# A change to a kernel

A Trainium2 kernel in Tile for eight cores. Each change is traced through the code before it is run; then its result is given, and at the end why.

## The inputs

From the reference program:

~~~python
D_MODEL = 2048
BATCH = 1
SEQ = 256
DEPTH = 1
CHUNK = 64
EPS = 1e-6
A_WIDTH = D_MODEL
A_GROUPS = 8
A_GROUP_W = A_WIDTH // A_GROUPS
A_BLOCK = 128
B_HEAD_DIM = 128
B_HEADS = D_MODEL // B_HEAD_DIM
KV_LATENT = D_MODEL // 4
IDX_HEADS = D_MODEL // 128
IDX_DIM = 64
TOPK_MAX = 256
Q_BLOCK = 128
D_FF = ((8 * D_MODEL + 3 * 256 - 1) // (3 * 256)) * 256
SPLIT_SIZES = (2 * A_WIDTH, B_HEADS * B_HEAD_DIM, KV_LATENT, IDX_HEADS * IDX_DIM, IDX_DIM, IDX_HEADS, 2 * D_MODEL)
N_IN = 2 * A_WIDTH + B_HEADS * B_HEAD_DIM + KV_LATENT + IDX_HEADS * IDX_DIM + IDX_DIM + IDX_HEADS + 2 * D_MODEL
kernel_name = "hybrid_gmlp_dsa_block"
_first_inputs = setup_float32
_narrow_inputs = setup_float32
~~~

The reference program's inputs, by name, type and shape, before any split over the cores:

~~~text
x: bfloat16 [1, 256, 2048]
norm1_g: bfloat16 [1, 2048]
w_in: bfloat16 [1, 2048, 11856]
a_ln_g: bfloat16 [1, 2048]
a_ln_b: bfloat16 [1, 2048]
a_w_s: bfloat16 [1, 8, 128, 128]
a_b_s: bfloat16 [1, 8, 128]
kv_norm_g: bfloat16 [1, 512]
w_uk: bfloat16 [1, 512, 16, 128]
w_uv: bfloat16 [1, 512, 16, 128]
w_oa: bfloat16 [1, 2048, 2048]
w_ob: bfloat16 [1, 2048, 2048]
w_out: bfloat16 [1, 2048, 2048]
norm2_g: bfloat16 [1, 2048]
w_ff_gate: bfloat16 [1, 2048, 5632]
w_ff_up: bfloat16 [1, 2048, 5632]
w_ff_down: bfloat16 [1, 5632, 2048]
final_g: bfloat16 [2048]
~~~

## The kernel

This version passes the check below. Parts that the changes do not touch are left out, as marked.

~~~python
import numpy as np
import concourse.bass as bass
import concourse.tile as tile
from concourse import mybir
BF = mybir.dt.bfloat16
F32 = mybir.dt.float32
ACT = mybir.ActivationFunctionType
ALU = mybir.AluOpType
AX = mybir.AxisListType
PEE = mybir.EngineType.PE
PLE = mybir.EngineType.Pool
SPE = mybir.EngineType.SP
C8 = ("core_a", "core_b", "hbm")
NEG = -1.0e30
GONE = -3.0e38
G = [list(range(8))]
EPS = 1e-6
def input_shard_spec():
    return {
        "a_ln_g": (None, C8),
        "a_ln_b": (None, C8),
        "a_w_s": (None, C8, None, None),
# ... lines 23 to 43 left out
    key = np.arange(256) // 64
# ... lines 45 to 49 left out
def kernel(tc, ins, outs):
# ... lines 51 to 61 left out
    ):
        ea = ap.tile([128, 2, 2048], BF, name="ea")
        eb = ap.tile([128, 2, 8, 256], BF, name="eb")
        ec = ap.tile([128, 2, 8, 256], BF, name="ec")
        ed = ap.tile([128, 2, 8, 256], BF, name="ed")
        qi = cp.tile([128, 8, 32], F32, name="qi")
        kT = cp.tile([128, 8, 32], F32, name="kT")
        cT = cp.tile([128, 8, 128], BF, name="cT")
        vsa = cp.tile([128, 8, 2, 2], F32, name="vsa")
        bias = cp.tile([128, 2, 256], BF, name="bias")
        s_all9 = cp.tile([128, 9, 4], F32, name="s_all")
        hst9 = cp.tile([128, 9, 2], F32, name="hst")
        s_all, hst = s_all9[:, 0:8], hst9[:, 0:8]
        css = cp.tile([128, 8, 1], F32, name="css")
        pk_all = cp.tile([80, 8, 32], F32, name="pk_all")
        c_part = cp.tile([128, 4, 2, 128], BF, name="c_part")
# ... lines 78 to 81 left out
def _body(tc, nc, ins, out, cc, cp, wp, ap, tp, pp, shared, c_part, s_all9, hst9, t_d, adm_d):
    V, S, PE, GP, SY = nc.vector, nc.scalar, nc.tensor, nc.gpsimd, nc.sync
    ea, eb, ec, ed, qi, kT, cT, vsa, bias, hst, s_all, css, pk_all = shared
    c_all = ec[:, 0].rearrange("p r t -> p (r t)")[:, 0:1024].rearrange("p (r t) -> p r t", r=8)
    x = ins["x"]
    wv = ins["w_in"][0].rearrange("(k p) n -> p k n", p=128)
    SYNC = mybir.DependencyInfo(mybir.DependencyClass.Sync, mybir.DependencyReason.DATA)
    sems = list(cc.sems)
    def exch(dst, src, pat, kind="repeat", **kw):
        sem = sems.pop(0)
        kw[kind] = pat
        inc = cc.remote_dma_broadcast_einops(dst, src, remote_sem=sem, **kw)
        cc.wait_inc(sem, inc, acquire=[dst])
    def gather(dst, src):
        exch(dst, src, "R p t -> S p R t")
    paced = []
    pace = [4]
    gate_on = None
    SCALE = 128.0 ** -0.5
    def ld(out, in_):
        d = SY.dma_start(out=out, in_=in_)
        if len(paced) >= pace[0]:
            tc.add_manual_dep(d.ins, paced[-pace[0]].ins.name, SYNC, reason="pace")
        elif gate_on is not None:
            tc.add_manual_dep(d.ins, gate_on.ins.name, SYNC, reason="behind the exchange")
        paced.append(d)
    w_g = wp.tile([128, 16, 704], BF, name="w_g")
    w_up = wp.tile([128, 16, 704], BF, name="w_up")
    xn = w_up[:].rearrange("p k n -> p (k n)")[:, 0:4096].rearrange("p (a d) -> p a d", a=2)
    xr = x[0].rearrange("(a p) d -> p a d", p=128)
    tblb = cp.tile([128, 256], BF, name="tblb")
    identb = tblb[:, 0:128]
    g1n = cp.tile([16, 128], BF, name="g1n")
    w_v = wp.tile([128, 16, 256], BF, name="w_v", tag="wbig", bufs=5)
    def x_chunk(c):
        SY.dma_start(out=xn[:, :, c * 512 : (c + 1) * 512], in_=xr[:, :, c * 512 : (c + 1) * 512])
    x_chunk(0)
    S.dma_start(out=g1n[:], in_=ins["norm1_g"][0].rearrange("(k p) -> k p", p=128))
    SY.dma_start(out=tblb[:], in_=t_d[:, :])
# ... lines 121 to 128 left out
    tiny = cp.tile([128, 1], F32, name="tiny")
    V.memset(tiny[:], 0.0)
    S.activation(out=tiny[:], in_=tiny[:], func=ACT.Gelu_apprx_tanh)
    pid = SY.partition_id()
    vpid = V.partition_id()
    w_kw = wp.tile([128, 2, 80], BF, name="w_kw")
    w_qi = wp.tile([128, 16, 128], BF, name="w_qi", tag="t4", bufs=2)
    w_ck = wp.tile([128, 2, 512], BF, name="w_ck", tag="t4", bufs=2)
    def halves(t, src, n=4):
        w = t.shape[1] // n
        for i in range(n):
            ld(t[:, i * w : (i + 1) * w, :], src[:, i * w : (i + 1) * w])
    def big(name):
        return wp.tile([128, 16, 256], BF, name=name, tag="wbig", bufs=5)
    def wbig(name, off):
        t = big(name)
        halves(t, wv[:, :, bass.ds(pid * 256 + off, 256)])
        return t
    def wsq(name, key):
        t = big(name)
        halves(t, ins[key][0].rearrange("(k p) n -> p k n", p=128))
        return t
    for c in range(4):
        ld(w_v[:, c * 4 : c * 4 + 4, :], wv[:, c * 4 : c * 4 + 4, bass.ds(pid * 256 + 2048, 256)])
        if c == 0:
            x_chunk(3)
    halves(w_qi, wv[:, :, bass.ds(pid * 128 + 6656, 128)])
    ld(w_kw[:], wv[:, bass.ds(pid * 2, 2), slice(7680, 7760)])
    ld(w_ck[:], wv[:, bass.ds(pid * 2, 2), slice(6144, 6656)])
    w_q = big("w_q")
    small = cp.tile([8, 128], BF, name="small")
    wsn = cp.tile([128, 128], BF, name="wsn")
    adm = cp.tile([32, 256], F32, name="adm_s")
    lng = cp.tile([128, 256], BF, name="lng")
    lnb = cp.tile([128, 256], BF, name="lnb")
    bs = cp.tile([128, 128], BF, name="bs")
    for c in range(4):
        ld(w_q[:, c * 4 : c * 4 + 4, :], wv[:, c * 4 : c * 4 + 4, bass.ds(pid * 256 + 4096, 256)])
        if c == 0:
            SY.dma_start(out=small[0:4, :], in_=ins["kv_norm_g"][0].rearrange("(a p) -> a p", p=128))
        elif c == 1:
            SY.dma_start(out=small[4:6, :], in_=ins["norm2_g"][0].rearrange("(a p) -> a p", p=128))
        elif c == 2:
            SY.dma_start(out=wsn[:], in_=ins["a_w_s"][0, 0])
        else:
            SY.dma_start(out=adm[:], in_=adm_d[bass.ds(pid, 1), :, :].rearrange("a p k -> (a p) k"))
    identf_t = cp.tile([128, 224], F32, name="identf")
    identf = identf_t[:, 0:128]
    esel = identf_t[:, 128:160]
    hmask = identf_t[:, 160:224].rearrange("p (r h) -> p r h", r=4)
    onesf = cp.tile([128, 128], F32, name="onesf")
    V.memset(onesf[:], 1.0)
    onesw = cp.tile([128, 128], BF, name="onesw")
    V.memset(onesw[:], 1.0)
    onesb = onesw[:, 0:1]
    mhalf = cp.tile([128, 4], F32, name="mhalf")
    V.memset(mhalf[:], -0.5)
    GP.tensor_copy(out=identf_t[:], in_=tblb[:, 0:224])
    def acc(shape, name):
        return pp.tile(shape, F32, name=name, tag="acc", bufs=4)
    def ptr(shape, name, dt=BF):
        return pp.tile(shape, dt, name=name, tag="tr", bufs=2)
    def psm(shape, name, dt=F32):
        return pp.tile(shape, dt, name=name, tag="sm", bufs=2)
    def t1k(shape, name, dt=F32):
        return tp.tile(shape, dt, name=name, tag="t1k", bufs=6)
    def rsqrt_mean(dst, src):
        GP.tensor_tensor(out=dst, in0=src, in1=mhalf[:, 0 : src.shape[-1]], op=ALU.pow)
    def rsqrt(dst, src, scale):
        n = src.shape[-1]
        t = tp.tile([src.shape[0], n], F32, name="rs_t")
        V.tensor_scalar(out=t[:], in0=src, scalar1=scale, scalar2=EPS, op0=ALU.mult, op1=ALU.add)
        GP.tensor_tensor(out=dst, in0=t[:], in1=mhalf[0 : src.shape[0], 0:n], op=ALU.pow)
    def bcast_d(nat, on_act=False):
        d = t1k([128, 2, 128], "bc_d")
        for a in range(2):
            if on_act:
                S.activation(out=d[:, a, :], in_=identf, func=ACT.Copy, scale=nat[:, a : a + 1])
            else:
                V.tensor_scalar(out=d[:, a, :], in0=identf, scalar1=nat[:, a : a + 1], scalar2=None, op0=ALU.mult)
        return d
    def bcast_hl(nat):
        hi = tp.tile([128, 2], BF, name="bc_h")
        V.tensor_copy(out=hi[:], in_=nat[:])
        hl = tp.tile([128, 2, 2], F32, name="bc_hl")
        V.tensor_copy(out=hl[:, 0], in_=hi[:])
        V.tensor_tensor(out=hl[:, 1], in0=nat[:], in1=hi[:], op=ALU.subtract)
        d = t1k([128, 2, 2, 128], "bc_e", BF)
        for i in range(2):
            for a in range(2):
                V.tensor_scalar(out=d[:, i, a, :], in0=identb, scalar1=hl[:, i, a : a + 1], scalar2=None, op0=ALU.mult)
        return d
    def bcast_hl_mm(d, name, on_act=False):
        ps = psm([128, 2, 128], "bc_ps")
        for i in range(2):
            PE.matmul(ps[:].rearrange("p a t -> p (a t)"), onesw[:], d[:, i].rearrange("p a t -> p (a t)"), start=(i == 0), stop=(i == 1))
        r = cp.tile([128, 2, 128], F32, name=name)
        (S.copy if on_act else V.tensor_copy)(out=r[:], in_=ps[:])
        return r
    def bcast_mm(d, name, on_act=False):
        ps = psm([128, 2, 128], "bc_ps")
        PE.matmul(ps[:].rearrange("p a t -> p (a t)"), onesf[:], d[:].rearrange("p a t -> p (a t)"), start=True, stop=True)
        r = cp.tile([128, 2, 128], F32, name=name)
        (S.copy if on_act else V.tensor_copy)(out=r[:], in_=ps[:])
        return r
    pwarm = acc([128, 512], "pwarm")
    def warm(n):
        for _ in range(n):
            PE.matmul(pwarm[:], zeros[:, 0:128], zeros, start=True, stop=True)
    warm(5)
    PE.matmul(pwarm[:, 0:256], zeros[:, 0:128], zeros[:, 0:256], start=True, stop=True)
    pg1 = ptr([128, 16], "pg1")
    PE.transpose(pg1[:], g1n[:], identb[0:16, 0:16])
    g1f = cp.tile([128, 16], F32, name="g1f")
    V.tensor_copy(out=g1f[:], in_=pg1[:])
    xh = ap.tile([128, 16, 256], BF, name="xh")
    xl = eb[:].rearrange("p a r t -> p (a r) t")
    junk = tp.tile([128, 256], BF, name="junk", bufs=1)
    pq = acc([128, 256], "pq")
    pqv = pq[:].rearrange("p (s a t) -> p s a t", s=8, a=2)
    def qi_mm(src, k, start, stop):
        PE.matmul(pqv, w_qi[:, k, :], src[:, k, :].rearrange("p (a s t) -> p s a t", a=2, s=8), start=start, stop=stop)
    vg = cp.tile([128, 2, 256], F32, name="vg", tag="C2", bufs=1)
    vst = cp.tile([128, 2, 2], F32, name="vst")
    ss = cp.tile([128, 2], F32, name="ss")
    rsx = cp.tile([128, 2], F32, name="rsx")
    pts = []
    pvs = [acc([128, 256], "pv") for _ in range(2)]
    def lo(k):
        V.scalar_tensor_tensor(out=xl[:, k, :], in0=pts[k // 4][:, k % 4, :], scalar=g1f[:, k : k + 1], in1=xh[:, k, :], op0=ALU.mult, op1=ALU.subtract)
    def v_mm(c):
        for tt in range(2):
            for k in range(c * 4, c * 4 + 4):
                PE.matmul(pvs[tt][:], xh[:, k, tt * 128 : (tt + 1) * 128], w_v[:, k, :], start=(k == 0), stop=(k == 15))
# ... lines 263 to 281 left out
    for tt in range(2):
        S.activation(out=ed[:, 0].rearrange("p r t -> p (r t)"), in_=xn[:, tt, :], func=ACT.Square, accum_out=ss[:, tt : tt + 1])
    rs_t = tp.tile([128, 2], F32, name="rs_t")
    V.tensor_scalar(out=rs_t[:], in0=ss[:], scalar1=1.0 / 2048, scalar2=EPS, op0=ALU.mult, op1=ALU.add)
    rsqrt_mean(rsx[:], rs_t[:])
    xc = tp.tile([128, 2, 2, 256], BF, name="xc", tag="gu")
    V.tensor_copy(out=xc[:, 0], in_=xh[:, bass.ds(vpid * 2, 2), :])
    V.tensor_copy(out=xc[:, 1], in_=xl[:, bass.ds(vpid * 2, 2), :])
# ... lines 290 to 310 left out
    for tt in range(2):
        S.activation(out=vg[:, tt, :], in_=pvs[tt][:], func=ACT.Gelu_apprx_tanh, scale=rsx[:, tt : tt + 1], accum_out=vst[:, 0, tt : tt + 1])
    for tt in range(2):
        S.activation(out=ed[:, 0, 0, :], in_=vg[:, tt, :], func=ACT.Square, accum_out=vst[:, 1, tt : tt + 1])
    kT_own = cp.tile([128, 32], F32, name="kT_own")
    V.tensor_reduce(out=kT_own[0:64, :], in_=pk_all[0:64].rearrange("p r t -> p t r"), axis=AX.X, op=ALU.add)
    k_copy = V.tensor_copy(out=kT_own[64:128, :], in_=kT_own[0:64, :])
    qi_own = t1k([128, 8, 32], "qi_own")
    V.tensor_copy(out=qi_own[:].rearrange("p s t -> p (s t)"), in_=pq[:])
# ... lines 320 to 323 left out
    wix = cp.tile([16, 4, 32], F32, name="wix")
    V.tensor_reduce(out=wix[:, 0, :], in_=pk_all[64:80].rearrange("p r t -> p t r"), axis=AX.X, op=ALU.add)
    V.tensor_copy(out=wix[:, 1:4, :], in_=wix[:, 0:1, :].to_broadcast([16, 3, 32]))
    xo = cp.tile([128, 2, 256], BF, name="xo")
    V.tensor_copy(out=xo[:], in_=xn[:, :, bass.ds(vpid * 256, 256)])
    qT = cp.tile([128, 2, 256], BF, name="qT")
    pqq = acc([128, 2, 256], "pqq")
    def q_mm(n, ks):
        for k in ks:
            PE.matmul(pqq[:, n, :], w_q[:, k, n * 128 : (n + 1) * 128], xh[:, k, :], start=(k == 0), stop=(k == 15))
    q_mm(0, range(16))
    rxf = rxb[:].rearrange("p a t -> p (a t)")
    nsr = cp.tile([128, 2], F32, name="nsr")
    V.tensor_scalar(out=nsr[:], in0=rsx[:], scalar1=-SCALE, scalar2=None, op0=ALU.mult)
    psr = cp.tile([128, 2], F32, name="psr")
    V.tensor_scalar(out=psr[:], in0=rsx[:], scalar1=SCALE, scalar2=None, op0=ALU.mult)
    rxc = cp.tile([128, 128], F32, name="rxc")
    V.tensor_copy(out=rxc[:], in_=rxf[:, bass.ds((vpid % 2) * 128, 128)])
    gt = [cp.tile([128, 2, 256], BF, name=f"g{nm}") for nm in "ab"]
    pgt = [None, None]
    def gate_mm(i, n, ks=range(16)):
        if n == 0 and ks[0] == 0:
            pgt[i] = acc([128, 2, 256], "pg")
        w = (w_ga, w_gb)[i]
        for k in ks:
            PE.matmul(pgt[i][:, n, :], w[:, k, n * 128 : (n + 1) * 128], xh[:, k, :], start=(k == 0), stop=(k == 15))
    def gate_act(i):
        gs = tp.tile([128, 2, 256], F32, name="gu")
        V.tensor_tensor(out=gs[:], in0=pgt[i][:], in1=rxf.unsqueeze(1).to_broadcast([128, 2, 256]), op=ALU.mult)
        th = tp.tile([128, 2, 256], BF, name="th", bufs=1)
        S.activation(out=th[:], in_=gs[:], func=ACT.Tanh, scale=0.5)
        V.tensor_scalar(out=gt[i][:], in0=th[:], scalar1=0.5, scalar2=0.5, op0=ALU.mult, op1=ALU.add)
    psm_w = psm([128, 16], "psm_w")
    PE.matmul(psm_w[:], wix[:].rearrange("p r t -> p (r t)"), identf[0:16, 0:16], start=True, stop=True)
    kTs = cp.tile([128, 2, 8, 16], F32, name="kTs")
    V.tensor_tensor(
# ... lines 360 to 364 left out
    wm = cp.tile([128, 4, 16], F32, name="wm")
    V.tensor_tensor(out=wm[:], in0=hmask, in1=psm_w[:].unsqueeze(1).to_broadcast([128, 4, 16]), op=ALU.mult)
    wrt = cp.tile([128, 4], F32, name="wrt")
    V.tensor_reduce(out=wrt[:], in_=wm[:], axis=AX.X, op=ALU.add)
    pws = ptr([128, 128], "pws")
    PE.transpose(pws[:], wsn[:], identb)
    psml = ptr([128, 8], "psml")
    PE.transpose(psml[:, 0:6], small[0:6, :], identb[0:6, 0:6])
    wsT = cp.tile([128, 128], BF, name="wsT")
    S.copy(out=wsT[:], in_=pws[:])
    GP.memset(wsT[64:128, 0:64], 0.0)
    kvg = cp.tile([128, 6], F32, name="kvg")
    S.copy(out=kvg[:], in_=psml[:, 0:6])
    rl = None
    for hh2 in range(2):
        for half in range(2):
            pl = (acc if rl is None or hh2 == 0 else psm)([128, 256], "pl")
            pr = slice(hh2 * 64, (hh2 + 1) * 64)
            PE.matmul(pl[:], qi[pr, half * 4 : (half + 1) * 4, :].rearrange("p r t -> p (r t)"), kTs[pr].rearrange("p a r t -> p (a r t)"), start=True, stop=True)
            rt = half * 2 + hh2
            if rt == 3:
                pcr = ptr([128, 128], "pcr", F32)
                for r in range(8):
                    PE.matmul(pcr[:], identb, c_all[:, r, :], start=(r == 0), stop=(r == 7))
                c_own = cp.tile([128, 128], BF, name="c_own")
                c_done = V.tensor_tensor(out=c_own[:], in0=pcr[:], in1=rxc[:], op=ALU.mult)
                gather(cT[:], c_own[:])
            rn = tp.tile([128, 256], F32, name="rl", bufs=2)
            if rl is None:
                V.tensor_scalar(out=rn[:], in0=pl[:], scalar1=0.0, scalar2=wrt[:, rt : rt + 1], op0=ALU.max, op1=ALU.mult)
            else:
                re_ = t1k([128, 256], "re_")
                S.activation(out=re_[:], in_=pl[:], func=ACT.Relu)
                V.scalar_tensor_tensor(out=rn[:], in0=re_[:], scalar=wrt[:, rt : rt + 1], in1=rl[:], op0=ALU.mult, op1=ALU.add)
            rl = rn
    w_u = big("w_u")
    uw = wv[:, :, bass.ds(pid * 256, 256)]
    gate_on = pk_copy
    paced.clear()
    halves(w_u[:, 0:8, :], uw[:, 0:8], 2)
    gate_on = k_copy
    paced.clear()
    halves(w_u[:, 8:16, :], uw[:, 8:16], 2)
    w_uk = wp.tile([128, 4, 2, 128], BF, name="w_uk")
    ld(w_uk[:], ins["w_uk"][0].rearrange("(k p) h d -> p k h d", p=128))
    w_uv = wp.tile([128, 4, 256], BF, name="w_uv")
    SY.dma_start(out=lng[:], in_=ins["a_ln_g"][0:1, :].to_broadcast([128, 256]))
    ld(w_uv[:], ins["w_uv"][0].rearrange("(k p) h d -> p k (h d)", p=128))
    SY.dma_start(out=lnb[:], in_=ins["a_ln_b"][0:1, :].to_broadcast([128, 256]))
    w_ga = big("w_ga")
    gav = wv[:, :, bass.ds(pid * 256 + 7760, 256)]
    SY.dma_start(out=bs[:], in_=ins["a_b_s"][0, 0:1, :].to_broadcast([128, 128]))
    gate_on = c_done
    paced.clear()
    halves(w_ga, gav)
    w_gb = wbig("w_gb", 9808)
    w_oa = wsq("w_oa_s", "w_oa")
    w_ob = big("w_ob_s")
    obv = ins["w_ob"][0].rearrange("(k p) n -> p k n", p=128)
    halves(w_ob[:, 0:4], obv[:, 0:4], 1)
    q_mm(1, range(16))
    def topk(n, between=None):
        nonlocal sc, tk
        for i in range(n):
            m8 = tp.tile([32, 8], F32, name="m8")
            tk = V.max(out=m8[:], in_=sc[:])
            if i == 0 and between is not None:
                between()
            sn = tp.tile([32, 256], F32, name="sn")
            V.match_replace(out=sn[:], in_to_replace=m8[:], in_values=sc[:], imm_value=GONE)
            sc = sn
    tk = None
    sc = cp.tile([32, 256], F32, name="sc")
    pu = acc([128, 2, 256], "pu")
    for n in range(2):
        for k in range(16):
            PE.matmul(pu[:, n, :], w_u[:, k, n * 128 : (n + 1) * 128], xh[:, k, :], start=(k == 0), stop=(k == 15))
            if n == 0 and k == 0:
                psc = psm([32, 256], "psc")
                PE.matmul(psc[:], esel, rl[:], start=True, stop=True)
                c_sq = cp.tile([128, 128], BF, name="c_sq")
                S.activation(out=c_sq[:], in_=c_own[:], func=ACT.Square)
                pcs = psm([128, 1], "pcs")
                PE.matmul(pcs[:], c_sq[:], onesb, start=True, stop=True)
                css_own = cp.tile([128, 1], F32, name="css_own")
                S.copy(out=css_own[:], in_=pcs[:])
                gather(css[:], css_own[:])
                S.copy(out=qT[:], in_=pqq[:])
                V.tensor_tensor(out=sc[:], in0=psc[:], in1=adm[:], op=ALU.add)
                vs4 = cp.tile([128, 4], F32, name="vs4")
                topk(1, lambda: V.tensor_reduce(out=vs4[:], in_=vsa[:].rearrange("p r a s -> p (a s) r"), axis=AX.X, op=ALU.add))
    mv = cp.tile([128, 4], F32, name="mv")
    GP.tensor_scalar(out=mv[:], in0=vs4[:], scalar1=1.0 / 2048, scalar2=None, op0=ALU.mult)
    msq = cp.tile([128, 2], F32, name="msq")
    GP.tensor_tensor(out=msq[:], in0=mv[:, 0:2], in1=mv[:, 0:2], op=ALU.mult)
    var = cp.tile([128, 2], F32, name="var")
    GP.tensor_tensor(out=var[:], in0=mv[:, 2:4], in1=msq[:], op=ALU.subtract)
    vare = cp.tile([128, 2], F32, name="vare")
    GP.tensor_scalar(out=vare[:], in0=var[:], scalar1=0.0, scalar2=EPS, op0=ALU.max, op1=ALU.add)
    rsv = cp.tile([128, 2], F32, name="rsv")
    GP.tensor_tensor(out=rsv[:], in0=vare[:], in1=mhalf[:, 0:2], op=ALU.pow)
    mr = cp.tile([128, 2], F32, name="mr")
    GP.tensor_tensor(out=mr[:], in0=mv[:, 0:2], in1=rsv[:], op=ALU.mult)
    nmv = cp.tile([128, 2], F32, name="nmv")
    GP.tensor_scalar(out=nmv[:], in0=mr[:], scalar1=-1.0, scalar2=None, op0=ALU.mult)
    cTf = cT[:].rearrange("p (k a) t -> p k (a t)", a=2)
    cg = ec[:, 1, 4:8, :]
    for k in range(4):
        S.activation(out=cg[:, k, :], in_=cTf[:, k, :], func=ACT.Copy, scale=kvg[:, k : k + 1])
    vn = cp.tile([128, 2, 256], BF, name="vn")
    us = tp.tile([128, 2, 256], F32, name="gu")
    v1s = []
    for tt in range(2):
        v1 = t1k([128, 256], "v1", BF)
        S.activation(out=v1[:], in_=vg[:, tt, :], func=ACT.Identity, scale=rsv[:, tt : tt + 1], bias=nmv[:, tt : tt + 1])
        v1s.append(v1)
    uc = tp.tile([128, 2, 256], F32, name="gu")
    S.copy(out=uc[:], in_=pu[:])
    gate_mm(0, 0, range(8))
    pkh = acc([128, 2, 256], "pkh")
# ... lines 485 to 492 left out
    csum = cp.tile([128, 2], F32, name="csum")
    topk(1, lambda: V.tensor_reduce(out=csum[:], in_=css[:].rearrange("p (k a) s -> p a (k s)", a=2), axis=AX.X, op=ALU.add))
    rsc = cp.tile([128, 2], F32, name="rsc")
    cse = cp.tile([128, 2], F32, name="cse")
    GP.tensor_scalar(out=cse[:], in0=csum[:], scalar1=1.0 / 512, scalar2=EPS, op0=ALU.mult, op1=ALU.add)
    rsqrt_mean(rsc[:], cse[:])
    for tt in range(2):
        v2 = t1k([128, 256], "v2", BF)
        GP.tensor_tensor(out=v2[:], in0=v1s[tt][:], in1=lng[:], op=ALU.mult)
        GP.tensor_tensor(out=vn[:, tt, :], in0=v2[:], in1=lnb[:], op=ALU.add)
    GP.tensor_tensor(out=us[:], in0=uc[:], in1=rxf.unsqueeze(1).to_broadcast([128, 2, 256]), op=ALU.mult)
    rcd = bcast_d(rsc, on_act=True)
    rcb = bcast_mm(rcd, "rcb", on_act=True)
    vh = cp.tile([128, 2, 256], BF, name="vh")
    uT = cp.tile([128, 2, 256], F32, name="uT", tag="D2", bufs=1)
    topk(2)
    for a in range(2):
        S.activation(out=vh[:, a, :], in_=pvh[:, a, :], func=ACT.Copy, scale=rsc[:, a : a + 1])
    S.activation(out=uT[:], in_=us[:], func=ACT.Gelu_apprx_tanh)
    S.activation(out=tiny[:], in_=tiny[:], func=ACT.Exp)
    gate_mm(0, 0, range(8, 16))
    topk(1)
    w_gu = wp.tile([128, 16, 128], BF, name="w_gu", tag="t4", bufs=2)
    b0 = cp.tile([32, 256], F32, name="b0")
    gate_on = V.tensor_scalar(out=b0[:], in0=sc[:], scalar1=-2.0e38, scalar2=NEG, op0=ALU.is_gt, op1=ALU.mult)
    paced.clear()
    halves(w_ob[:, 4:16], obv[:, 4:16], 3)
    w_out = big("w_out_s")
    outv = ins["w_out"][0].rearrange("(k p) n -> p k n", p=128)
    halves(w_out[:, 0:4], outv[:, 0:4], 1)
    gv = ins["w_ff_gate"][0].rearrange("(k p) n -> p k n", p=128)
    uv_ = ins["w_ff_up"][0].rearrange("(k p) n -> p k n", p=128)
    b_own = cp.tile([32, 256], BF, name="b_own")
    V.tensor_tensor(out=b_own[:], in0=b0[:], in1=adm[:], op=ALU.add)
    exch(bias[:], b_own[:], "R (a t) s -> S (R t) a s", sizes={"a": 2})
    khT = cp.tile([128, 2, 256], BF, name="khT")
    V.tensor_tensor(out=khT[:], in0=pkh[:], in1=rcb[:].rearrange("p a t -> p (a t)").unsqueeze(1).to_broadcast([128, 2, 256]), op=ALU.mult)
    ya_own = cp.tile([128, 512], BF, name="ya_own")
    gate_mm(0, 1, range(8))
    psv = ptr([128, 2, 2, 128], "psv", F32)
    for n in range(2):
        for tt in range(2):
            PE.matmul(psv[:, n, tt, :], vn[:, tt, n * 128 : (n + 1) * 128], wsT[:], start=True, stop=True)
    sv = cp.tile([128, 4, 128], F32, name="sv", tag="B2", bufs=1)
    V.tensor_tensor(out=sv[:], in0=psv[:].rearrange("p n a t -> p (n a) t"), in1=bs[:].unsqueeze(1).to_broadcast([128, 4, 128]), op=ALU.add)
    gate_mm(0, 1, range(8, 12))
    pats, sms, pes, pbs = [], [], [], []
    sbs = wp.tile([128, 2, 2, 256], F32, name="sbs", tag="t4", bufs=2)
    for tt in range(2):
        nk = 128 * (tt + 1)
        pat = acc([128, 2, 256], "pat")
        for h in range(2):
            PE.matmul(pat[:, h, 0:nk], qT[:, h, tt * 128 : (tt + 1) * 128], khT[:, h, 0:nk], start=True, stop=True)
        pats.append(pat)
    for tt in range(2):
        nk = 128 * (tt + 1)
        pat = pats[tt]
        mx = tp.tile([128, 2], F32, name="mx")
        sb = sbs[:, tt]
        for h in range(2):
            V.tensor_tensor_reduce(out=sb[:, h, 0:nk], in0=pat[:, h, 0:nk], in1=bias[:, tt, 0:nk], scale=1.0, scalar=GONE, op0=ALU.add, op1=ALU.max, accum_out=mx[:, h : h + 1])
        nm = tp.tile([128, 2], F32, name="nm")
        for h in range(2):
            V.tensor_scalar(out=nm[:, h : h + 1], in0=mx[:, h : h + 1], scalar1=nsr[:, tt : tt + 1], scalar2=None, op0=ALU.mult)
        sm = tp.tile([128, 2], F32, name="sm_")
        pe_ = t1k([128, 2, 256], "pe_", BF)
        for h in range(2):
            S.activation(out=pe_[:, h, 0:nk], in_=sb[:, h, 0:nk], func=ACT.Exp, bias=nm[:, h : h + 1], scale=psr[:, tt : tt + 1], accum_out=sm[:, h : h + 1])
        sms.append(sm)
        pes.append(pe_)
    GP.tensor_tensor(out=ya_own[:], in0=sv[:].rearrange("p a t -> p (a t)"), in1=uT[:].rearrange("p a t -> p (a t)"), op=ALU.mult)
    ya = ea[:].rearrange("p a d -> p (a d)").rearrange("p (r t) -> p r t", r=8)
    gather(ya, ya_own[:])
    for tt in range(2):
        nk = 128 * (tt + 1)
        ri = tp.tile([128, 2], F32, name="ri")
        V.reciprocal(out=ri[:], in_=sms[tt][:])
        for h in range(2):
            pb = tp.tile([128, 256], BF, name="pb", bufs=4)
            V.tensor_scalar(out=pb[:, 0:nk], in0=pes[tt][:, h, 0:nk], scalar1=ri[:, h : h + 1], scalar2=None, op0=ALU.mult)
            pbs.append(pb)
    def p_transpose(tt):
        pT = ptr([128, 2, 2, 128], "pT")
        for h in range(2):
            for a in range(tt + 1):
                PE.transpose(pT[:, h, a, :], pbs[tt * 2 + h][:, a * 128 : (a + 1) * 128], identb)
        pTs = tp.tile([128, 2, 2, 128], BF, name="pTs")
        near = V.tensor_copy(out=pTs[:, :, 0 : tt + 1, :], in_=pT[:, :, 0 : tt + 1, :])
        return pTs, near
    def attend(tt, pTs):
        py = psm([128, 2, 128], "py")
        for h in range(2):
            for a in range(tt + 1):
                PE.matmul(py[:, h, :], vh[:, a, h * 128 : (h + 1) * 128], pTs[:, h, a, :], start=(a == 0), stop=(a == tt))
        yb_own = tp.tile([128, 2, 128], BF, name="yb_own")
        S.copy(out=yb_own[:], in_=py[:])
        gather(eb[:, tt], yb_own[:].rearrange("p n t -> p (n t)"))
    gate_mm(0, 1, range(12, 16))
    gate_mm(1, 0, range(14))
    pxo = psm([128, 2, 256], "pxo", BF)
    for n in range(2):
        for tt in range(2):
            PE.transpose(pxo[:, n, tt * 128 : (tt + 1) * 128], xo[:, tt, n * 128 : (n + 1) * 128], identb)
    xoT = cp.tile([128, 2, 256], BF, name="xoT")
    S.copy(out=xoT[:], in_=pxo[:])
    pT0, _ = p_transpose(0)
    gate_mm(1, 0, range(14, 16))
    gate_mm(1, 1, range(4))
    pT1, gate_on = p_transpose(1)
    paced.clear()
    halves(w_out[:, 4:16], outv[:, 4:16], 3)
    halves(w_g[:, 0:8, 0:256], gv[:, 0:8, 0:256], 2)
    def u01(i):
        ld(w_up[:, i * 4 : i * 4 + 4, 0:256], uv_[:, i * 4 : i * 4 + 4, 0:256])
    attend(0, pT0)
    gate_mm(1, 1, range(4, 8))
# ... lines 609 to 616 left out
    av = cp.tile([128, 2, 256], F32, name="av", tag="C2", bufs=1)
    xg = cp.tile([128, 2, 256], F32, name="xg", tag="B2", bufs=1)
    for o in range(2):
        V.tensor_scalar(out=xg[:, o, :], in0=xoT[:, o, :], scalar1=kvg[:, 4 + o : 5 + o], scalar2=None, op0=ALU.mult)
    hT = cp.tile([128, 2, 256], F32, name="hT", tag="D2", bufs=1)
    hnat = cp.tile([128, 2, 256], F32, name="hnat")
    hst_own = cp.tile([128, 2], F32, name="hst_own")
    def square_mm(name, w, rhs):
        p = acc([128, 2, 128], name)
        for o in range(2):
            for k in range(16):
                PE.matmul(p[:, o, :], w[:, k, o * 128 : (o + 1) * 128], rhs(k // 2, k % 2), start=(k == 0), stop=(k == 15))
        return p
    def split_mm(name, w, rhs, interleave):
        ps = [acc([128, 128], f"{name}{o}") for o in range(2)]
        order = [(n, o) for n in range(2) for o in range(2)] if interleave else [(n, o) for o in range(2) for n in range(2)]
        for n, o in order:
            for r in range(8):
                PE.matmul(ps[o][:], w[:, 2 * r + n, o * 128 : (o + 1) * 128], rhs(r, n), start=(n == 0 and r == 0), stop=(n == 1 and r == 7))
        return ps
    def mix(tt):
        ts = slice(tt * 128, (tt + 1) * 128)
        pa = square_mm("pa", w_oa, lambda r, n: yav[:, r, n, tt, :])
        V.tensor_tensor(out=av[:, :, ts], in0=pa[:], in1=gt[0][:, :, ts], op=ALU.mult)
        bm = t1k([128, 2, 128], "bm")
        m_own = tp.tile([128, 2, 128], BF, name="m_own")
        if tt == 0:
            pb_ = square_mm("pb_", w_ob, lambda r, n: yv[:, tt, r, n, :])
            near = V.tensor_tensor(out=bm[:], in0=pb_[:], in1=gt[1][:, :, ts], op=ALU.mult)
            V.tensor_tensor(out=m_own[:], in0=bm[:], in1=av[:, :, ts], op=ALU.add)
            gather(ec[:, tt], m_own[:].rearrange("p n t -> p (n t)"))
            return near
        pbs_ = split_mm("pb_", w_ob, lambda r, n: yv[:, tt, r, n, :], False)
        for o in range(2):
            near = V.tensor_tensor(out=bm[:, o], in0=pbs_[o][:], in1=gt[1][:, o, ts], op=ALU.mult)
            V.tensor_tensor(out=m_own[:, o], in0=bm[:, o], in1=av[:, o, ts], op=ALU.add)
            gather(mv_[:, tt, :, o, :], m_own[:, o])
        return near
    def project(tt):
        ts = slice(tt * 128, (tt + 1) * 128)
        hg_own = tp.tile([128, 2, 128], BF, name="hg_own")
        ph = split_mm("ph", w_out, lambda r, n: mv_[:, tt, r, n, :], tt == 1)
        for o in range(2):
            near = V.scalar_tensor_tensor(out=hg_own[:, o, :], in0=ph[o][:], scalar=kvg[:, 4 + o : 5 + o], in1=xg[:, o, ts], op0=ALU.mult, op1=ALU.add)
            gather(hv[:, tt, :, o, :], hg_own[:, o, :])
        for o in range(2):
            V.tensor_tensor(out=hT[:, o, ts], in0=ph[o][:], in1=xoT[:, o, ts], op=ALU.add)
        return near
    def h_rows(tt):
        phn = psm([128, 256], "phn")
        for n in range(2):
            tr = PE.transpose(phn[:, n * 128 : (n + 1) * 128], hT[:, n, tt * 128 : (tt + 1) * 128], identf)
        S.activation(out=junk[:], in_=phn[:], func=ACT.Square, scale=2048**-0.5, accum_out=hst_own[:, tt : tt + 1])
        V.tensor_copy(out=hnat[:, tt, :], in_=phn[:])
        return tr
    gate_on = mix(0)
    paced.clear()
    halves(w_g[:, 8:16, 0:256], gv[:, 8:16, 0:256], 2)
    gate_on = mix(1)
    paced.clear()
    u01(0)
# ... lines 678 to 682 left out
    fg = cp.tile([128, 256], BF, name="fg")
# ... lines 684 to 686 left out
    fbuf = [ea[:, 0], ea[:, 1], eb[:, 0], eb[:, 1], ec[:, 0], ec[:, 1]]
    fbuf = [f.rearrange("p (r t) -> p r t", r=8) if i < 2 else f for i, f in enumerate(fbuf)]
    sgs = {}
    def ffn_mm(ps, w, cs, tts=None):
        for tt in (None,) if tts is None else tts:
            for i in range(16):
                n, r = (i % 2, i // 2) if tts is None else (i // 8, i % 8)
                rhs = hv[:, :, r, n, :] if tt is None else hv[:, tt, r, n, :]
                dst = ps.rearrange("p (a t) -> p a t", a=2)
                PE.matmul(dst if tt is None else dst[:, tt, :], w[:, 2 * r + n, cs], rhs, start=(i == 0), stop=(i == 15))
    def gate_silu(j, ps):
        gs = t1k([128, 256], "gs")
        V.tensor_tensor(out=gs[:], in0=ps, in1=rhf, op=ALU.mult)
        sg = tp.tile([128, 256], F32, name="sg", bufs=4)
        S.activation(out=sg[:], in_=gs[:], func=ACT.Silu)
        V.tensor_tensor(out=sg[:], in0=sg[:], in1=rhf, op=ALU.mult)
        sgs[j] = sg
    fo = [None]
    def up_mul(j, ps):
        f_own = tp.tile([128, 256], BF, name="f_own", tag="f_own", bufs=4)
        fo[0] = V.tensor_tensor(out=f_own[:], in0=ps, in1=sgs[j][:], op=ALU.mult)
        gather(fbuf[j], f_own[:])
    def cols(j):
        return slice(j * 128, (j + 1) * 128)
    first = [(acc([128, 256], f"p{nm}{j}"), w, j) for nm, w in (("g", w_g), ("u", w_up)) for j in range(2)]
    for p, w, j in first[0:2]:
        ffn_mm(p[:], w, cols(j), (0,))
    gate_on = h_rows(1)
    S.activation(out=tiny[:], in_=tiny[:], func=ACT.Silu)
    gather(hst[:], hst_own[:])
    paced.clear()
    wdn = ins["w_ff_down"][0].rearrange("(r f) n -> r f n", r=8)
    w_dp = [wp.tile([128, 2, 8, 256], BF, name=f"w_dp{j}", tag="wbig", bufs=5) for j in range(3)]
    w_d = [w_dp[j // 2][:, j % 2] for j in range(5)]
    w_dr = w_dp[2][:, 1, 0:4]
    for i in range(8):
        w, v, k = (w_g, gv, i) if i < 4 else (w_up, uv_, i - 4)
        ld(w[:, k * 4 : k * 4 + 4, 256:704], v[:, k * 4 : k * 4 + 4, 256:704])
        SY.dma_start(out=w_dp[2][i * 16 : (i + 1) * 16, 1, 0:4, :], in_=wdn[i, 640:704, :].rearrange("(c p) n -> p c n", p=16))
    SY.dma_start(out=fg[:], in_=ins["final_g"][:].unsqueeze(0).to_broadcast([128, 256]))
    pace[0] = 6
    for j in range(4):
        halves(w_d[j], wdn[:, j * 128 : (j + 1) * 128, :].rearrange("r p n -> p r n"), 2)
    pace[0] = 4
    hss = cp.tile([128, 2], F32, name="hss")
    V.tensor_reduce(out=hss[:], in_=hst9[:].rearrange("p r a -> p a r"), axis=AX.X, op=ALU.add)
    rsh = cp.tile([128, 2], F32, name="rsh")
    rsqrt_mean(rsh[:], hss[:])
    rhd = bcast_hl(rsh)
    for p, w, j in first[0:2]:
        ffn_mm(p[:], w, cols(j), (1,))
    ffn_mm(first[2][0][:], w_up, cols(0), (0, 1))
    ffn_mm(first[3][0][:], w_up, cols(1), (0,))
    rhf = bcast_hl_mm(rhd, "rhb")[:].rearrange("p a t -> p (a t)")
    for p, w, j in first[0:2]:
        gate_silu(j, p[:])
# ... lines 743 to 745 left out
    for j in range(2, 5):
        p = acc([128, 256], "pg")
        ffn_mm(p[:], w_g, cols(j))
        gate_silu(j, p[:])
    for i, w in enumerate((w_g, w_up)):
        V.tensor_copy(out=w_gu[:, :, i * 64 : (i + 1) * 64], in_=w[:, :, 640:704])
    for j in range(2, 5):
# ... lines 753 to 755 left out
        if j == 3:
            gate_on = fo[0]
            paced.clear()
            halves(w_d[4], wdn[:, 512:640, :].rearrange("r p n -> p r n"), 2)
    p = acc([128, 256], "pgu")
    ffn_mm(p[:], w_gu, slice(0, 128))
    f_own = tp.tile([128, 256], BF, name="f_own", tag="f_own", bufs=4)
    gu = tp.tile([128, 2, 256], F32, name="gu")
    sg = tp.tile([128, 256], F32, name="sg", bufs=4)
    V.tensor_tensor(out=gu[0:64, 0, :], in0=p[0:64, :], in1=rhf[0:64, :], op=ALU.mult)
    S.activation(out=sg[0:64, :], in_=gu[0:64, 0, :], func=ACT.Silu)
    V.tensor_tensor(out=gu[0:64, 1, :], in0=p[64:128, :], in1=rhf[64:128, :], op=ALU.mult)
    V.tensor_tensor(out=f_own[0:64, :], in0=sg[0:64, :], in1=gu[0:64, 1, :], op=ALU.mult)
# ... lines 769 to 772 left out
    def down(dst, tt, cs, js):
        for j in js:
            for r in range(8 if j < 5 else 4):
                PE.matmul(dst, fbuf[j][:, r, tt * 128 : (tt + 1) * 128], w_d[j][:, r, cs] if j < 5 else w_dr[:, r, cs], start=(j == 0 and r == 0), stop=(j == 5 and r == 3))
    halves_ = [slice(0, 128), slice(128, 256)]
    quarters = [(pd0[0], 0, 0), (pd0[1], 0, 1), (pd1[0], 1, 0), (pd1[1], 1, 1)]
    for p_, tt, h in quarters:
        down(p_[:], tt, halves_[h], range(2))
    for p_, tt, h in quarters[0:3]:
# ... lines 782 to 786 left out
    s_own = cp.tile([128, 4], F32, name="s_own")
    def tail(i, ps, tt, cs):
        n = cs.stop - cs.start
        h2 = t1k([128, 256], "h2")[:, 0:n]
        V.tensor_tensor(out=h2, in0=ps, in1=hnat[:, tt, cs], op=ALU.add)
        o_own = tp.tile([128, 256], BF, name="o_own", tag="f_own", bufs=4)
        V.tensor_tensor_reduce(out=junk[:, 0:n], in0=h2, in1=h2, scale=1.0 / 2048, scalar=0.0, op0=ALU.mult, op1=ALU.add, accum_out=s_own[:, i : i + 1])
        V.tensor_tensor(out=o_own[:, 0:n], in0=h2, in1=fg[:, cs], op=ALU.mult)
        if i % 2:
            gather(s_all[:, :, i - 1 : i + 1], s_own[:, i - 1 : i + 1])
        gather(ed[:, tt, :, cs], o_own[:, 0:n])
    def scale(i, n):
        so = tp.tile([128, 1], F32, name="so")
        V.tensor_reduce(out=so[:], in_=s_all9[:, :, i : i + n], axis=AX.XY, op=ALU.add)
        rf = tp.tile([128, 1], F32, name="rf")
        rsqrt_mean(rf[:], so[:])
        return rf
    def store(tt, rf):
        res = xh[:].rearrange("p (a k) t -> p a (k t)", a=2)[:, tt, :]
        for a, b, on_act in ((0, 512, True), (512, 2048, False)) if tt == 0 else ((0, 512, False), (512, 1472, False), (1472, 2048, True)):
            o_ = ed[:, tt].rearrange("p r t -> p (r t)")[:, a:b]
            if on_act:
                S.activation(out=res[:, a:b], in_=o_, func=ACT.Copy, scale=rf[:])
            else:
                V.tensor_scalar(out=res[:, a:b], in0=o_, scalar1=rf[:], scalar2=None, op0=ALU.mult)
            (S if on_act else SY).dma_start(out=out[0, tt * 128 : (tt + 1) * 128, a:b], in_=res[:, a:b])
# ... lines 813 to 821 left out
~~~

## The check

Each version is built for the chip and then run in the instruction-level simulator with its race detector on. The run must end, and the outputs must be finite and agree with the reference within bounds. A version can fail by a data race, a semaphore race, a deadlock, NaN or inf, wrong values, a read of memory that it has not written, or a refusal by the build. The simulator fills memory that was never written with NaN and refuses most reads of bytes that still belong to an earlier tile. Tile gives a tile its slot at its first write; tiles of one tag take their slots in the order in which the code first writes them, while other ready work may be reordered; a deadlock over slots is found when the kernel is built.

## Change 1, to the kernel above

~~~diff
--- before.py
+++ after.py
@@ -156,11 +156,9 @@
     ld(w_kw[:], wv[:, bass.ds(pid * 2, 2), slice(7680, 7760)])
     ld(w_ck[:], wv[:, bass.ds(pid * 2, 2), slice(6144, 6656)])
     w_q = big("w_q")
-    small = cp.tile([8, 128], BF, name="small")
+    small = cp.tile([10, 128], BF, name="small")
     wsn = cp.tile([128, 128], BF, name="wsn")
     adm = cp.tile([32, 256], F32, name="adm_s")
-    lng = cp.tile([128, 256], BF, name="lng")
-    lnb = cp.tile([128, 256], BF, name="lnb")
     bs = cp.tile([128, 128], BF, name="bs")
     for c in range(4):
         ld(w_q[:, c * 4 : c * 4 + 4, :], wv[:, c * 4 : c * 4 + 4, bass.ds(pid * 256 + 4096, 256)])
@@ -168,10 +166,13 @@
             SY.dma_start(out=small[0:4, :], in_=ins["kv_norm_g"][0].rearrange("(a p) -> a p", p=128))
         elif c == 1:
             SY.dma_start(out=small[4:6, :], in_=ins["norm2_g"][0].rearrange("(a p) -> a p", p=128))
+            for i, key in ((6, "a_ln_g"), (8, "a_ln_b")):
+                SY.dma_start(out=small[i : i + 2, :], in_=ins[key][0].rearrange("(a p) -> a p", p=128))
         elif c == 2:
             SY.dma_start(out=wsn[:], in_=ins["a_w_s"][0, 0])
         else:
             SY.dma_start(out=adm[:], in_=adm_d[bass.ds(pid, 1), :, :].rearrange("a p k -> (a p) k"))
+            SY.dma_start(out=bs[:], in_=ins["a_b_s"][0, 0:1, :].to_broadcast([128, 128]))
     identf_t = cp.tile([128, 224], F32, name="identf")
     identf = identf_t[:, 0:128]
     esel = identf_t[:, 128:160]
@@ -199,35 +200,25 @@
         t = tp.tile([src.shape[0], n], F32, name="rs_t")
         V.tensor_scalar(out=t[:], in0=src, scalar1=scale, scalar2=EPS, op0=ALU.mult, op1=ALU.add)
         GP.tensor_tensor(out=dst, in0=t[:], in1=mhalf[0 : src.shape[0], 0:n], op=ALU.pow)
-    def bcast_d(nat, on_act=False):
-        d = t1k([128, 2, 128], "bc_d")
-        for a in range(2):
-            if on_act:
-                S.activation(out=d[:, a, :], in_=identf, func=ACT.Copy, scale=nat[:, a : a + 1])
-            else:
-                V.tensor_scalar(out=d[:, a, :], in0=identf, scalar1=nat[:, a : a + 1], scalar2=None, op0=ALU.mult)
-        return d
-    def bcast_hl(nat):
+    def bcast_hl(nat, on_act=False):
         hi = tp.tile([128, 2], BF, name="bc_h")
-        V.tensor_copy(out=hi[:], in_=nat[:])
+        E = GP if on_act else V
+        E.tensor_copy(out=hi[:], in_=nat[:])
         hl = tp.tile([128, 2, 2], F32, name="bc_hl")
-        V.tensor_copy(out=hl[:, 0], in_=hi[:])
-        V.tensor_tensor(out=hl[:, 1], in0=nat[:], in1=hi[:], op=ALU.subtract)
+        E.tensor_copy(out=hl[:, 0], in_=hi[:])
+        E.tensor_tensor(out=hl[:, 1], in0=nat[:], in1=hi[:], op=ALU.subtract)
         d = t1k([128, 2, 2, 128], "bc_e", BF)
         for i in range(2):
             for a in range(2):
-                V.tensor_scalar(out=d[:, i, a, :], in0=identb, scalar1=hl[:, i, a : a + 1], scalar2=None, op0=ALU.mult)
+                if on_act:
+                    S.activation(out=d[:, i, a, :], in_=identb, func=ACT.Copy, scale=hl[:, i, a : a + 1])
+                else:
+                    V.tensor_scalar(out=d[:, i, a, :], in0=identb, scalar1=hl[:, i, a : a + 1], scalar2=None, op0=ALU.mult)
         return d
     def bcast_hl_mm(d, name, on_act=False):
         ps = psm([128, 2, 128], "bc_ps")
         for i in range(2):
             PE.matmul(ps[:].rearrange("p a t -> p (a t)"), onesw[:], d[:, i].rearrange("p a t -> p (a t)"), start=(i == 0), stop=(i == 1))
-        r = cp.tile([128, 2, 128], F32, name=name)
-        (S.copy if on_act else V.tensor_copy)(out=r[:], in_=ps[:])
-        return r
-    def bcast_mm(d, name, on_act=False):
-        ps = psm([128, 2, 128], "bc_ps")
-        PE.matmul(ps[:].rearrange("p a t -> p (a t)"), onesf[:], d[:].rearrange("p a t -> p (a t)"), start=True, stop=True)
         r = cp.tile([128, 2, 128], F32, name=name)
         (S.copy if on_act else V.tensor_copy)(out=r[:], in_=ps[:])
         return r
@@ -368,13 +359,13 @@
     V.tensor_reduce(out=wrt[:], in_=wm[:], axis=AX.X, op=ALU.add)
     pws = ptr([128, 128], "pws")
     PE.transpose(pws[:], wsn[:], identb)
-    psml = ptr([128, 8], "psml")
-    PE.transpose(psml[:, 0:6], small[0:6, :], identb[0:6, 0:6])
+    psml = ptr([128, 10], "psml")
+    PE.transpose(psml[:], small[:], identb[0:10, 0:10])
     wsT = cp.tile([128, 128], BF, name="wsT")
     S.copy(out=wsT[:], in_=pws[:])
     GP.memset(wsT[64:128, 0:64], 0.0)
-    kvg = cp.tile([128, 6], F32, name="kvg")
-    S.copy(out=kvg[:], in_=psml[:, 0:6])
+    kvg = cp.tile([128, 10], F32, name="kvg")
+    S.copy(out=kvg[:], in_=psml[:])
     rl = None
     for hh2 in range(2):
         for half in range(2):
@@ -397,31 +388,38 @@
                 S.activation(out=re_[:], in_=pl[:], func=ACT.Relu)
                 V.scalar_tensor_tensor(out=rn[:], in0=re_[:], scalar=wrt[:, rt : rt + 1], in1=rl[:], op0=ALU.mult, op1=ALU.add)
             rl = rn
+    pwb = ptr([128, 128], "pwb", F32)
+    PE.matmul(pwb[:], onesw[:], wsT[:], start=True, stop=True)
+    lnr = cp.tile([128, 2, 128], F32, name="lnr")
+    for n in range(2):
+        S.activation(out=lnr[:, n, :], in_=pwb[:], func=ACT.Copy, scale=kvg[:, 8 + n : 9 + n])
+    GP.tensor_tensor(out=lnr[:], in0=lnr[:], in1=bs[:].unsqueeze(1).to_broadcast([128, 2, 128]), op=ALU.add)
     w_u = big("w_u")
     uw = wv[:, :, bass.ds(pid * 256, 256)]
     gate_on = pk_copy
     paced.clear()
-    halves(w_u[:, 0:8, :], uw[:, 0:8], 2)
+    halves(w_u[:, 0:8, :], uw[:, 0:8], 1)
     gate_on = k_copy
     paced.clear()
-    halves(w_u[:, 8:16, :], uw[:, 8:16], 2)
+    halves(w_u[:, 8:16, :], uw[:, 8:16], 1)
     w_uk = wp.tile([128, 4, 2, 128], BF, name="w_uk")
     ld(w_uk[:], ins["w_uk"][0].rearrange("(k p) h d -> p k h d", p=128))
     w_uv = wp.tile([128, 4, 256], BF, name="w_uv")
-    SY.dma_start(out=lng[:], in_=ins["a_ln_g"][0:1, :].to_broadcast([128, 256]))
     ld(w_uv[:], ins["w_uv"][0].rearrange("(k p) h d -> p k (h d)", p=128))
-    SY.dma_start(out=lnb[:], in_=ins["a_ln_b"][0:1, :].to_broadcast([128, 256]))
     w_ga = big("w_ga")
     gav = wv[:, :, bass.ds(pid * 256 + 7760, 256)]
-    SY.dma_start(out=bs[:], in_=ins["a_b_s"][0, 0:1, :].to_broadcast([128, 128]))
     gate_on = c_done
     paced.clear()
-    halves(w_ga, gav)
-    w_gb = wbig("w_gb", 9808)
-    w_oa = wsq("w_oa_s", "w_oa")
+    pace[0] = 3
+    halves(w_ga, gav, 2)
+    w_gb = big("w_gb")
+    halves(w_gb, wv[:, :, bass.ds(pid * 256 + 9808, 256)], 2)
+    w_oa = big("w_oa_s")
+    halves(w_oa, ins["w_oa"][0].rearrange("(k p) n -> p k n", p=128), 2)
     w_ob = big("w_ob_s")
     obv = ins["w_ob"][0].rearrange("(k p) n -> p k n", p=128)
     halves(w_ob[:, 0:4], obv[:, 0:4], 1)
+    pace[0] = 4
     q_mm(1, range(16))
     def topk(n, between=None):
         nonlocal sc, tk
@@ -473,11 +471,8 @@
         S.activation(out=cg[:, k, :], in_=cTf[:, k, :], func=ACT.Copy, scale=kvg[:, k : k + 1])
     vn = cp.tile([128, 2, 256], BF, name="vn")
     us = tp.tile([128, 2, 256], F32, name="gu")
-    v1s = []
     for tt in range(2):
-        v1 = t1k([128, 256], "v1", BF)
-        S.activation(out=v1[:], in_=vg[:, tt, :], func=ACT.Identity, scale=rsv[:, tt : tt + 1], bias=nmv[:, tt : tt + 1])
-        v1s.append(v1)
+        S.activation(out=vn[:, tt, :], in_=vg[:, tt, :], func=ACT.Identity, scale=rsv[:, tt : tt + 1], bias=nmv[:, tt : tt + 1])
     uc = tp.tile([128, 2, 256], F32, name="gu")
     S.copy(out=uc[:], in_=pu[:])
     gate_mm(0, 0, range(8))
@@ -496,13 +491,9 @@
     cse = cp.tile([128, 2], F32, name="cse")
     GP.tensor_scalar(out=cse[:], in0=csum[:], scalar1=1.0 / 512, scalar2=EPS, op0=ALU.mult, op1=ALU.add)
     rsqrt_mean(rsc[:], cse[:])
-    for tt in range(2):
-        v2 = t1k([128, 256], "v2", BF)
-        GP.tensor_tensor(out=v2[:], in0=v1s[tt][:], in1=lng[:], op=ALU.mult)
-        GP.tensor_tensor(out=vn[:, tt, :], in0=v2[:], in1=lnb[:], op=ALU.add)
     GP.tensor_tensor(out=us[:], in0=uc[:], in1=rxf.unsqueeze(1).to_broadcast([128, 2, 256]), op=ALU.mult)
-    rcd = bcast_d(rsc, on_act=True)
-    rcb = bcast_mm(rcd, "rcb", on_act=True)
+    rcd = bcast_hl(rsc, on_act=True)
+    rcb = bcast_hl_mm(rcd, "rcb", on_act=True)
     vh = cp.tile([128, 2, 256], BF, name="vh")
     uT = cp.tile([128, 2, 256], F32, name="uT", tag="D2", bufs=1)
     topk(2)
@@ -516,7 +507,7 @@
     b0 = cp.tile([32, 256], F32, name="b0")
     gate_on = V.tensor_scalar(out=b0[:], in0=sc[:], scalar1=-2.0e38, scalar2=NEG, op0=ALU.is_gt, op1=ALU.mult)
     paced.clear()
-    halves(w_ob[:, 4:16], obv[:, 4:16], 3)
+    halves(w_ob[:, 4:16], obv[:, 4:16], 1)
     w_out = big("w_out_s")
     outv = ins["w_out"][0].rearrange("(k p) n -> p k n", p=128)
     halves(w_out[:, 0:4], outv[:, 0:4], 1)
@@ -534,7 +525,8 @@
         for tt in range(2):
             PE.matmul(psv[:, n, tt, :], vn[:, tt, n * 128 : (n + 1) * 128], wsT[:], start=True, stop=True)
     sv = cp.tile([128, 4, 128], F32, name="sv", tag="B2", bufs=1)
-    V.tensor_tensor(out=sv[:], in0=psv[:].rearrange("p n a t -> p (n a) t"), in1=bs[:].unsqueeze(1).to_broadcast([128, 4, 128]), op=ALU.add)
+    for n in range(2):
+        V.scalar_tensor_tensor(out=sv[:, 2 * n : 2 * n + 2, :], in0=psv[:, n], scalar=kvg[:, 6 + n : 7 + n], in1=lnr[:, n, :].unsqueeze(1).to_broadcast([128, 2, 128]), op0=ALU.mult, op1=ALU.add)
     gate_mm(0, 1, range(8, 12))
     pats, sms, pes, pbs = [], [], [], []
     sbs = wp.tile([128, 2, 2, 256], F32, name="sbs", tag="t4", bufs=2)
@@ -600,8 +592,9 @@
     gate_mm(1, 1, range(4))
     pT1, gate_on = p_transpose(1)
     paced.clear()
-    halves(w_out[:, 4:16], outv[:, 4:16], 3)
-    halves(w_g[:, 0:8, 0:256], gv[:, 0:8, 0:256], 2)
+    halves(w_out[:, 4:8], outv[:, 4:8], 1)
+    halves(w_out[:, 8:16], outv[:, 8:16], 1)
+    halves(w_g[:, 0:8, 0:256], gv[:, 0:8, 0:256], 1)
     def u01(i):
         ld(w_up[:, i * 4 : i * 4 + 4, 0:256], uv_[:, i * 4 : i * 4 + 4, 0:256])
     attend(0, pT0)
@@ -671,7 +664,7 @@
         return tr
     gate_on = mix(0)
     paced.clear()
-    halves(w_g[:, 8:16, 0:256], gv[:, 8:16, 0:256], 2)
+    halves(w_g[:, 8:16, 0:256], gv[:, 8:16, 0:256], 1)
     gate_on = mix(1)
     paced.clear()
     u01(0)
@@ -721,12 +714,12 @@
     w_dr = w_dp[2][:, 1, 0:4]
     for i in range(8):
         w, v, k = (w_g, gv, i) if i < 4 else (w_up, uv_, i - 4)
-        ld(w[:, k * 4 : k * 4 + 4, 256:704], v[:, k * 4 : k * 4 + 4, 256:704])
+        if k % 2 == 0:
+            ld(w[:, k * 4 : k * 4 + 8, 256:704], v[:, k * 4 : k * 4 + 8, 256:704])
         SY.dma_start(out=w_dp[2][i * 16 : (i + 1) * 16, 1, 0:4, :], in_=wdn[i, 640:704, :].rearrange("(c p) n -> p c n", p=16))
     SY.dma_start(out=fg[:], in_=ins["final_g"][:].unsqueeze(0).to_broadcast([128, 256]))
-    pace[0] = 6
     for j in range(4):
-        halves(w_d[j], wdn[:, j * 128 : (j + 1) * 128, :].rearrange("r p n -> p r n"), 2)
+        halves(w_d[j], wdn[:, j * 128 : (j + 1) * 128, :].rearrange("r p n -> p r n"), 1)
     pace[0] = 4
     hss = cp.tile([128, 2], F32, name="hss")
     V.tensor_reduce(out=hss[:], in_=hst9[:].rearrange("p r a -> p a r"), axis=AX.X, op=ALU.add)
@@ -756,7 +749,7 @@
         if j == 3:
             gate_on = fo[0]
             paced.clear()
-            halves(w_d[4], wdn[:, 512:640, :].rearrange("r p n -> p r n"), 2)
+            halves(w_d[4], wdn[:, 512:640, :].rearrange("r p n -> p r n"), 1)
     p = acc([128, 256], "pgu")
     ffn_mm(p[:], w_gu, slice(0, 128))
     f_own = tp.tile([128, 256], BF, name="f_own", tag="f_own", bufs=4)
~~~

### Trace

1. The diff, in order.
 - `small` grows from 8 to 10 rows; `lng` and `lnb` go. `small[6:8]` and `small[8:10]` are loaded from `a_ln_g` and `a_ln_b`, and the `bs` load moves into the `c == 3` arm.
 - `bcast_d` and `bcast_mm` go; `bcast_hl` gains `on_act` (Pool for the split, ScalarE for the diagonals).
 - `psml` becomes [128, 10] and `kvg` [128, 10].
 - New `pwb` (tag "tr", 2 buffers) and `lnr` [128, 2, 128] F32.
 - Chunk counts of `halves` shrink in many places; `pace[0]` is 3 from `w_ga` to the first part of `w_ob`; `wbig` and `wsq` calls are inlined.
 - `vn` is written directly by ScalarE; the `v1` and `v2` tiles go; `rcb` goes through `bcast_hl_mm`.
 - `sv` becomes two `scalar_tensor_tensor` instructions.
 - In the FFN loop the `ld` loads take 8 k-rows each; `pace[0] = 6` goes.

2. Who writes each byte of `small` before the transpose? Rows 0:4 come from `kv_norm_g`, 4:6 from `norm2_g`, i = 6 writes 6:8, i = 8 writes 8:10. The old broadcast `ins["a_ln_g"][0:1, :].to_broadcast([128, 256])` shows 256 local values, so "(a p) -> a p" with p = 128 gives [2, 128]. All ten rows are written, and `small[:]` is exactly ten rows. No unwritten row enters `PE.transpose(psml[:], small[:], identb[0:10, 0:10])`.

3. Is that transpose legal? The input has 10 partitions and 128 columns, the identity is 10 by 10, and the output is [128, 10] bf16, the input's dtype. The Trainium skill's PSUM page says that a transpose of 2-byte elements writes two slots as one 4-byte word and that an odd count zeroes a half-word. Ten is even with unit step from the tile's start, so each element lands at its address. `S.copy(out=kvg[:], in_=psml[:])` reads exactly those ten columns. Columns 4 and 5 are still `norm2_g`, so `kvg[:, 4 + o : 5 + o]` is unchanged; columns 6, 7 hold gamma and 8, 9 beta.

4. Is the algebra equal? Before, vn = z·g + b, `psv[:, n, tt, :]` held the sum over s of vn[s, n·128+p]·wsT[s, t], and `sv` was that plus bs[t]. With vn = z, this equals g[p]·psv' + b[p]·(sum over s of wsT[s, t]) + bs[t]. `PE.matmul(pwb[:], onesw[:], wsT[:], ...)` has K = 128 and an all-ones [128, 128] stationary operand, so every partition holds the column sums. For n = 0 the scale is `kvg[:, 8:9]` and for n = 1 `kvg[:, 9:10]`: beta at features 0–127 and 128–255. Gamma comes from 6:7 and 7:8. The feature is the output partition of `psv`, so per-partition scalars are the right kind. The identity holds, and one bf16 rounding of vn has replaced several.

5. Does `pwb` see the masked weight? `GP.memset(wsT[64:128, 0:64], 0.0)` stands above the matmul, after `S.copy(out=wsT...)`. Tile orders the matmul after both writers, as it does for the later `psv` matmul. The two uses see the same matrix.

6. Operands of the new instructions. The `lnr` activations read PSUM on ScalarE with a [128, 1] scale and write F32 SBUF. `GP.tensor_tensor(out=lnr[:], in0=lnr[:], in1=bs...)` has only SBUF operands, shapes [128, 2, 128] with `bs` broadcast in the middle dim; in-place is element for element. `bs` is loaded earlier than before, in arm c = 3, so its bytes exist. The `sv` instruction takes `psv[:, n]` as its one PSUM tensor; the page warns about two, and `lnr` is in SBUF. For n = 0 it writes sv rows 0:2, for n = 1 rows 2:4, which is the old "(n a)" order.

7. Can the extra "tr" tile close a slot cycle? The printed order is pg1, pws, psml, pcr, pwb, psv, pT. `pcr` takes the slot of `pws`, freed by the `wsT` copy; `pwb` takes that of `psml`, freed by the `kvg` copy; `psv` takes that of `pcr`, freed by `c_done`. The next tile needs `pwb` released, which two ScalarE activations do once `kvg` exists. Those need nothing later on PE. On ScalarE the neighbours are the `re_` activations before and the `c_sq` square after; `c_sq` waits on `c_own`, already computed from `pcr`. On Pool the `lnr` add precedes the mean and variance chain and waits only for `lnr` and `bs`. The waits run forward only.

8. `bcast_hl(rsc, on_act=True)`: Pool copies rsc to bf16 `hi`, copies back to F32, and subtracts; all in SBUF. ScalarE scales `identb` by `hl[:, i, a : a + 1]`. For i = 0 the diagonal is exactly hi, for i = 1 lo rounded to bf16. Two matmuls with start at i = 0 and stop at i = 1 sum hi + lo in fp32, about sixteen bits. Is that enough for `khT`, which is bf16? Yes. `bc_e` takes 2·2·128·2 = 1024 bytes, like `bc_d`, and the tag loses four v1/v2 tiles.

9. Removed names. Printed uses of `bcast_d` and `bcast_mm` were only the `rcd` and `rcb` lines, both replaced; whether left-out lines (the `rxb` build) call them is not visible. `lng`, `lnb` and `v1s` have no printed reader left. `wbig` and `wsq` remain defined.

10. Coverage of the weight loads. `w_u`: 0:8 and 8:16. `w_ga`, `w_gb`, `w_oa` with n = 2: 0:8 and 8:16. `w_ob`: 0:4, then 4:16. `w_out`: 0:4, 4:8, 8:16. `w_g` low columns: 0:8 and 8:16. FFN loop: i = 0 loads w_g rows 0:8, i = 1 loads none, i = 2 rows 8:16, i = 4 and 6 the same for w_up. Each `w_d[j]` has shape [128, 8, 256], so n = 1 covers r = 0..7. No row is left unwritten, and sources keep matching slices. The offsets 7760 and 9808 are unchanged.

11. Pacing by hand at pace 3 after clear: ga0, ga1, gb0 hang on `c_done`; gb1 on ga0; oa0 on ga1; oa1 on gb0; ob on gb1. Each dependency points to an earlier DMA of the same queue. Slots of "wbig": w_v, w_q, w_u, w_ga, w_gb fill five; w_oa waits for w_v's readers and w_ob for those of w_q, including `q_mm(1)`. `q_mm(1)` needs `xh` and `w_q`, neither behind w_ob. The first-write order of the tag, w_dp[2] first among the three, is as before. Does a larger DMA exceed a limit? 128 partitions × 12 runs over 16 engines is 96 descriptors, far below the DMA page's 65,535.

12. Space: `lnr` adds 1024 bytes per partition, while `lng` and `lnb` return 512 each; `kvg` adds 16 bytes. The net is negligible.

13. Weighing: no fault was found in the printed lines. The residue is a hidden use of a removed helper. The riskiest new access is the `sv` read of `lnr` and `kvg[:, 6 + n : 7 + n]`, closed by the loads `small[i : i + 2, :]` and the ten-column `S.copy(out=kvg[:], in_=psml[:])`. The forecast is that the version will pass.

Verdict before the run: it passes the check (chance of passing: 88 in 100).

### Result

The version passed the check.

## Why change 1 passed

A near version read memory that it had not written, or went out of bounds:

~~~text
concourse.bass_interp.WorkerFailure: Worker process crashed during simulation: 1 (exit code 1), 2 (exit code 1), 3 (exit code 1), 4 (exit code 1), 5 (exit code 1), 6 (exit code 1), 7 (exit code 1), 8 (exit code 1)
Worker 1 raised RuntimeError: Attempt to read data for sbuf tensor bs_168 (id: 33) accessed memory that's uninitialized
(The other workers' errors are in this exception's `raised`, and on stderr.)
~~~

From that version to this one:

~~~diff
--- before.py
+++ after.py
@@ -173,4 +173,5 @@
         else:
             SY.dma_start(out=adm[:], in_=adm_d[bass.ds(pid, 1), :, :].rearrange("a p k -> (a p) k"))
+            SY.dma_start(out=bs[:], in_=ins["a_b_s"][0, 0:1, :].to_broadcast([128, 128]))
     identf_t = cp.tile([128, 224], F32, name="identf")
     identf = identf_t[:, 0:128]
@@ -408,5 +409,4 @@
     w_ga = big("w_ga")
     gav = wv[:, :, bass.ds(pid * 256 + 7760, 256)]
-    SY.dma_start(out=bs[:], in_=ins["a_b_s"][0, 0:1, :].to_broadcast([128, 128]))
     gate_on = c_done
     paced.clear()
~~~

The change makes `bs` be read earlier. Its first reader used to be the `sv` addition, far below the load beside `w_ga`. Now `GP.tensor_tensor(out=lnr[:], in0=lnr[:], in1=bs[:].unsqueeze(1)...)` reads it right after the `rl` loop, above `w_u = big("w_u")`.

The near version still had the `bs` load after `gav = wv[...]`, so in program order the read came before the only write. Tile derives dependencies from the order in which instructions are traced, so a write that follows a read cannot feed it. The message names the tile: `bs_168` "accessed memory that's uninitialized". It does not name the reader, but the kernel before the change passed with the load in that place, so the reader is a line that the change added above it, and the `lnr` addition is the only such line that reads `bs`.

The passing version's `SY.dma_start(out=bs[:], in_=ins["a_b_s"][0, 0:1, :]...)` in the `else` arm of the `w_q` loop runs at c = 3, before that addition, and fills all 128 × 128 elements, so Tile makes the addition wait for it.

The new reads of `small` hold as well: rows 6:10 of `small` are loaded at c = 1, above the ten-row transpose and the `kvg` copy. The rule comes from the message and the order of the code.

On a chip. No chip run of this version is shown, and a pass in the simulator leaves that open.

The trace in hindsight. The forecast was right. Step 6 decided it: "`bs` is loaded earlier than before, in arm c = 3, so its bytes exist". Step 13 nevertheless named the `sv` read of `lnr` and `kvg` as riskiest; the near version broke at `bs`. Step 11 is too wide in "Each dependency points to an earlier DMA of the same queue": ga0, ga1 and gb0 hang on `c_done`, a VectorE instruction, as the sentence before it says. That instruction also comes earlier in the code, so the conclusion stands. Step 9's doubt, a hidden use of `bcast_d` or `bcast_mm` in the left-out lines, is settled by the pass: such a call in the kernel's path would have failed the build.

To carry over. When a change adds an earlier reader of a tile, check that the tile's load is also traced above that reader, since a load left at its old place below it cannot supply the bytes.
